# A change to a kernel

A Trainium2 kernel in raw Bass. Each change is traced through the code before it is run; then its result is given, and at the end why.

## The inputs

From the reference program:

~~~python
D_MODEL = 1024
BATCH = 1
SEQ = 256
DEPTH = 1
N_HEADS = 8
HEAD_DIM = 64
ATTN_WIDTH = N_HEADS * HEAD_DIM
CONV_WIDTH = D_MODEL // 2
CONV_KERNEL = 31
MOBA_BLOCK = 256
MOBA_TOPK = 3
Q_CHUNK = 64
D_FF = 4 * D_MODEL
EPS = 1e-6
IN_COLS = 3 * ATTN_WIDTH + 2 * CONV_WIDTH + 2 * D_MODEL
kernel_name = "hybrid_moba_conformer_conv_block"
_drawn_inputs = setup_inputs
def setup_inputs(seed: int = 0) -> dict:
    key = jax.random.key(seed)
    ks = jax.random.split(key, 20)
    n = jax.random.normal
    f = jnp.float32
    return {
        "x": n(ks[0], (BATCH, SEQ, D_MODEL), f),
        "g_mix": 1.0 + 0.02 * n(ks[1], (DEPTH, D_MODEL), f),
        "w_in": n(ks[2], (DEPTH, D_MODEL, IN_COLS), f) * D_MODEL ** -0.5,
        "b_glu": 0.02 * n(ks[3], (DEPTH, 2 * CONV_WIDTH), f),
        "w_dw": n(ks[4], (DEPTH, CONV_KERNEL, CONV_WIDTH), f) * CONV_KERNEL ** -0.5,
        "b_dw": 0.02 * n(ks[5], (DEPTH, CONV_WIDTH), f),
        "ln_g": 1.0 + 0.02 * n(ks[6], (DEPTH, CONV_WIDTH), f),
        "ln_b": 0.02 * n(ks[7], (DEPTH, CONV_WIDTH), f),
        "w_conv_pw": n(ks[8], (DEPTH, CONV_WIDTH, D_MODEL), f) * CONV_WIDTH ** -0.5,
        "b_conv_pw": 0.02 * n(ks[9], (DEPTH, D_MODEL), f),
        "w_attn_up": n(ks[10], (DEPTH, ATTN_WIDTH, D_MODEL), f) * ATTN_WIDTH ** -0.5,
        "w_out": n(ks[11], (DEPTH, D_MODEL, D_MODEL), f) * D_MODEL ** -0.5,
        "g_ffn": 1.0 + 0.02 * n(ks[12], (DEPTH, D_MODEL), f),
        "w_ff1": n(ks[13], (DEPTH, D_MODEL, D_FF), f) * D_MODEL ** -0.5,
        "w_ff2": n(ks[14], (DEPTH, D_FF, D_MODEL), f) * D_FF ** -0.5,
        "g_final": 1.0 + 0.02 * n(ks[15], (D_MODEL,), f),
    }
def setup_inputs(seed=0):
    import zlib
    import numpy as np
    out = dict(_drawn_inputs(seed))
    spreads = {}
    factors = {'g_mix': 6.01,
     'b_glu': 8.0,
     'b_dw': 12.966,
     'ln_g': 26.14,
     'ln_b': 26.5,
     'b_conv_pw': 18.977,
     'g_ffn': 8.832,
     'g_final': 8.102}
    for name, (base, spread) in spreads.items():
        noise = np.random.default_rng([zlib.crc32(name.encode()), seed]).standard_normal(out[name].shape)
        drawn = base * np.exp(spread * noise) if base else spread * noise
        out[name] = __import__('jax').numpy.asarray(drawn.astype(out[name].dtype))
    for name, factor in factors.items():
        out[name] = (out[name] * factor).astype(out[name].dtype)
    return out
~~~

## The kernel

This version passes the check below. Parts that the changes do not touch are left out, as marked.

~~~python
from contextlib import ExitStack
import concourse.bass as bass
from concourse import mybir
P = 128
T = 256
TT = T // P
D = 1024
KD = D // P
HEADS, HD = 8, 64
A = HEADS * HD
C = D // 2
CC = C // P
TAPS = 31
F = 4 * D
W = 512
HK = 4
EPS = 1e-6
SCALE = HD ** -0.5
MASKED = -1e30
SLOTS = 4
WARM = 9
AHEAD = 3
AHEAD_LOOP = 2
ORDER = [3, 4, 0, 1, 2, 5, 6, 7, 8]
UG, Q, K, V, GA, GC = 1, 2, 3, 4, 5, 7
U_ATTN = 2 * len(ORDER)
U_CONV = U_ATTN + 2
U_OUT = U_CONV + 2
U_FF = U_OUT + 4
FB = F // W
U_LOOP = U_FF + 2
U_LAST = U_LOOP + 4 * (FB - 1)
UNITS = U_LAST + 2
assert U_LOOP % SLOTS == 0
S_VEC = 1
GLU_AT = {2: 0, 4: 1}
S_QT, S_KT = 6, 8
S_ATT = 9
PAIRS = HEADS // 2
S_OLO = S_ATT + 6
S_BIAS = 14
S_LN = 16
S_SILU = U_ATTN
CONV = [(tap, c) for tap in range(1, 10) for c in (0, 1)]
CONV += [(tap, c) for tap in range(1, 10) for c in (2, 3)]
CONV += [(tap, c) for tap in range(10, TAPS) for c in range(4)]
CONV_AT = {2: 6, 3: 12, 4: 9, 5: 9, 6: 9, 7: 9, 8: 9, 9: 11, 10: 12, 11: 12, 12: 12, 13: 9, 14: 1}
assert len(CONV) == sum(CONV_AT.values()) == (TAPS - 1) * 4
F32 = mybir.dt.float32
F32R = mybir.dt.float32r
BF16 = mybir.dt.bfloat16
ALU = mybir.AluOpType
ACT = mybir.ActivationFunctionType
AX = mybir.AxisListType
V_BGLU, V_BDW, V_LNG, V_LNB, V_GFFN = 0, 8, 12, 16, 20
VROWS = 28
def conv_share(step):
    first = sum(CONV_AT[m] for m in CONV_AT if m < step)
    return range(first, first + CONV_AT.get(step, 0))
def conv_before(m):
    tap, c = CONV[m]
    return CONV.index((tap - 1, c)) if tap > 1 else None
def build(nc, x, g_mix, w_in, b_glu, w_dw, b_dw, ln_g, ln_b, w_conv_pw, b_conv_pw,
          w_attn_up, w_out, g_ffn, w_ff1, w_ff2, g_final, out):
# ... lines 65 to 72 left out
    def unit_source(n):
# ... lines 74 to 77 left out
        if n < U_OUT:
            v = wattn_v if n < U_CONV else wconv_v
            col = (n - U_ATTN) % 2
            return v[:, :, col * W:col * W + W]
# ... lines 82 to 85 left out
    def glu_source(n, part):
        b, half = divmod(n, 2)
        col = (ORDER[0] + part) * W + b * W // 2
        return win_v[:, HK * half:HK * half + HK, col:col + W // 2]
    with ExitStack() as ctx:
        def sb(name, shape, dt=F32):
            return ctx.enter_context(nc.sbuf_tensor(name, shape, dt))
        def sem(name):
            return ctx.enter_context(nc.semaphore(name))
# ... lines 95 to 109 left out
        PAD = TAPS - 1
# ... lines 111 to 131 left out
        ln_var = sb("ln_var", [P, TT])
        smax = sb("smax", [P, PAIRS, 4])
        nbias = sb("nbias", [P, PAIRS, 4])
        psums = sb("psums", [P, PAIRS, 4])
        rinv = sb("rinv", [P, PAIRS, 4])
        gmix_rows = o_t[0:KD, 2, 0:P]
        vec_rows = o_t[0:VROWS, 0, 0:P]
# ... lines 139 to 143 left out
        ps = ctx.enter_context(nc.psum_tensor("ps", [P, 8, W], F32))
        TB, SB0 = 4, 6
        def x_chunk(k):
            bank = (4, 5, 2, 3)[k // 2]
            return ps[:, bank, k % 2 * T:k % 2 * T + T]
        def tile_chunks(bank, t):
            return ps[:, bank + t, :].rearrange("p (c t) -> p c t", c=4)
        def o_pair():
            return ps[:, TB + 1, T:2 * T]
        def chunks(bank):
            return ps[:, bank:bank + 2, :].rearrange("p b n -> p (b n)").rearrange("p (c t) -> p c t", c=4)
# ... lines 155 to 169 left out
        const_made = sem("const_made")
        ident_made = sem("ident_made")
        vec_tr = sem("vec_tr")
        vec_made = sem("vec_made")
# ... lines 174 to 178 left out
        rstd_made = sem("rstd_made")
        evac = sem("evac")
        glu_tr = sem("glu_tr")
        glu_sig = sem("glu_sig")
# ... lines 183 to 194 left out
        qk_tr = sem("qk_tr")
        qk_made = sem("qk_made")
        scored = sem("scored")
        max_made = sem("max_made")
        nbias_made = sem("nbias_made")
        exp_made = sem("exp_made")
        p_tr = sem("p_tr")
        pt_made = sem("pt_made")
        pv_done = sem("pv_done")
        rinv_made = sem("rinv_made")
        norm_made = sem("norm_made")
        ot_made = sem("ot_made")
        o_hi = sem("o_hi")
        o_lo = sem("o_lo")
# ... lines 209 to 237 left out
        def raw_count(n):
            return 16 * (n // SLOTS + 2)
        @block.sync
        def _(sp):
            def load(n, source):
                if n >= SLOTS:
                    sp.wait_ge(lo_made, n - SLOTS + 1)
                sp.dma_start(raw[:, n % SLOTS], source).then_inc(raw_full[n % SLOTS], 16)
            def load_halves(n, rows, full):
                for part in range(2):
                    sp.dma_start(raw[:, n, rows, part * W // 2:(part + 1) * W // 2],
                                 glu_source(n, part)[:, rows]).then_inc(full, 16)
# ... lines 250 to 253 left out
            for n in range(1, U_LOOP):
                if n // 2 <= UG:
                    load_halves(n, slice(0, HK), raw_full[n])
                else:
                    load(n, unit_source(n))
                if n == 1:
# ... lines 260 to 271 left out
            with sp.Fori(0, FB - 1) as i:
                for j in range(4):
                    if j < 2:
                        source = wff1_v[:, HK * j:HK * j + HK, bass.ds(i * W + W, W)]
                    else:
                        source = wff2_v[bass.ds(i, 1), :, :, (j - 2) * W:(j - 1) * W].rearrange("f p c n -> p (f c) n")
                    sp.wait_ge(lo_made, i * 4 + (U_LOOP + j - SLOTS + 1))
# ... lines 279 to 286 left out
        def _(pool):
            nc.gpsimd.memset(ident[:], 0.0).then_inc(const_made, 1)
            pool.wait_ge(const_made, 1)
            nc.gpsimd.affine_select(out=ident[:], in_=ident[:], compare_op=ALU.not_equal, fill=1.0, base=0,
                                    pattern=[[-1, P]], channel_multiplier=1).then_inc(ident_made, 1)
            nc.gpsimd.memset(mask_b[:], 0.0).then_inc(const_made, 1)
            nc.gpsimd.memset(half_neg[:], -0.5).then_inc(const_made, 1)
# ... lines 294 to 297 left out
            nc.gpsimd.affine_select(out=mask_b[:], in_=mask_b[:], compare_op=ALU.is_ge, fill=MASKED, base=P,
                                    pattern=[[-1, T]], channel_multiplier=1).then_inc(ident_made, 1)
            pool.wait_ge(ident_made, 1)
            nc.gpsimd.tensor_copy(ident_b[:], ident[:]).then_inc(ident_made, 1)
            pool.wait_ge(const_made, 3)
            def inverse_root(k, source, count):
                pool.wait_ge(ms_made, count)
                n = source.shape[1]
                nc.gpsimd.tensor_tensor(rstd[:, k, 0:n], source, half_neg[:, 0:n], ALU.pow).then_inc(rstd_made, 1)
# ... lines 307 to 315 left out
        def _(act):
            act.dma_start(gmix_rows, g_mix.rearrange("l (c p) -> (l c) p", p=P)).then_inc(gmix_full, 16)
            def high(n):
                act.wait_ge(raw_full[n % SLOTS], raw_count(n))
                if n >= SLOTS:
                    act.wait_ge(used, n - SLOTS + 1)
                part = slice(0, HK) if n else slice(2, HK)
                nc.scalar.copy(w_hi[:, n % SLOTS, part], raw[:, n % SLOTS, part]).then_inc(hi_made, 1)
            act.wait_ge(zero_made, 1)
# ... lines 325 to 338 left out
            def take(b):
# ... lines 340 to 347 left out
                elif b == V:
                    dst, fn = v_nat[:], ACT.Copy
                else:
                    g, col = divmod(b - GA, 2)
                    dst, fn = gates[:, g, :, col * W:col * W + W], ACT.Sigmoid
                for t in range(TT):
                    last = nc.scalar.activation(dst[:, t], ps[:, bank + t], fn, scale=rstd[:, 0, t:t + 1])
                last.then_inc(evac, 1)
            def qk_out(i, bank):
                act.wait_ge(qk_tr, i + 1)
                nc.scalar.copy(qk_t[:, i], chunks(bank)).then_inc(qk_made, 1)
            def exps(p):
                act.wait_ge(nbias_made, p + 1)
                for h in range(2):
                    nc.scalar.activation(probs[:, 256 * h:256 * h + 256], ps[:, SB0 + h, 0:256], ACT.Exp,
                                         bias=nbias[:, p, h:h + 1], scale=SCALE, accum_out=psums[:, p, h:h + 1])
                for h in range(2):
                    last = nc.scalar.activation(probs[:, 512 + 128 * h:640 + 128 * h], ps[:, SB0 + h, 256:384],
                                                ACT.Exp, bias=nbias[:, p, 2 + h:3 + h], scale=SCALE,
                                                accum_out=psums[:, p, 2 + h:3 + h])
                last.then_inc(exp_made, 1)
            def normalise(p):
                act.wait_ge(rinv_made, p + 1)
                act.wait_ge(exp_made, p + 1)
                for h in range(2):
                    part = probs[:, 256 * h:256 * h + 256]
                    nc.scalar.activation(part, part, ACT.Copy, scale=rinv[:, p, h:h + 1])
                for h in range(2):
                    part = probs[:, 512 + 128 * h:640 + 128 * h]
                    last = nc.scalar.activation(part, part, ACT.Copy, scale=rinv[:, p, 2 + h:3 + h])
                last.then_inc(norm_made, 1)
            def o_out(p):
                act.wait_ge(pv_done, p + 1)
                nc.scalar.copy(o_t[:, p], o_pair()).then_inc(ot_made, 1)
            def probs_out(p):
                act.wait_ge(p_tr, p + 1)
                if p:
                    act.wait_ge(pv_done, p)
                nc.scalar.copy(probs_t[:], ps[:, TB:TB + 2, :].rearrange("p b n -> p (b n)")[:, 0:768]).then_inc(pt_made, 1)
            for n in range(U_LOOP):
# ... lines 388 to 412 left out
                if n < U_ATTN and n % 2 == 1 and n // 2 < GA:
                    take(n // 2)
                if S_ATT + 2 <= n < S_ATT + 2 + PAIRS:
                    o_out(n - S_ATT - 2)
                if S_ATT + 1 <= n <= S_ATT + PAIRS:
                    probs_out(n - S_ATT - 1)
                if S_ATT <= n < S_ATT + PAIRS:
                    exps(n - S_ATT)
                    normalise(n - S_ATT)
                if n == S_ATT + PAIRS - 1:
                    take(GA)
                if n < U_ATTN and n % 2 == 1 and n // 2 > GA:
                    take(n // 2)
                if n == S_OLO:
                    act.wait_ge(ot_made, PAIRS)
                    nc.scalar.copy(b_hi[:, 0:CC], o_t[:]).then_inc(o_hi, 1)
                if n == S_SILU:
# ... lines 430 to 442 left out
                if n in (U_OUT + 3, U_FF):
                    half = 0 if n == U_OUT + 3 else 1
                    act.wait_ge(h_tr, half + 1)
                    for c in range(4):
# ... lines 447 to 453 left out
            def cross_out(blocks, units):
                for half in range(2):
                    if half == 0:
                        act.wait_ge(ff1_half, blocks)
                    else:
                        act.wait_ge(used, units)
                    nc.scalar.copy(hid[:, 2 * half:2 * half + 2],
                                   ps[:, TB + 2 * half:TB + 2 * half + 2, T:2 * T]).then_inc(cross_made, 1)
            def hidden_high(dst, blocks):
                act.wait_ge(square_made, blocks)
                nc.scalar.copy(dst[:, 0:4], hid_sq).then_inc(f_hi, 1)
# ... lines 465 to 491 left out
        def _(dve):
            def low(n):
                dve.wait_ge(hi_made, n + 1)
                nc.vector.tensor_tensor(w_lo[:, n % SLOTS], raw[:, n % SLOTS], w_hi[:, n % SLOTS].bitcast(F32),
                                        ALU.subtract).then_inc(lo_made, 1)
# ... lines 497 to 518 left out
            def conv_products(step):
                for m in conv_share(step):
                    tap, c = CONV[m]
                    if tap == 1:
                        dve.wait_ge(conv_first, c + 1)
                    else:
                        dve.wait_ge(conv_step, conv_before(m) + 1)
                    w = tap * CC + c
                    nc.vector.scalar_tensor_tensor(out=conv[:, c], in0=z[:, c, tap:tap + T], scalar=dw[:, w:w + 1],
                                                   in1=conv[:, c], op0=ALU.mult, op1=ALU.add).then_inc(conv_step, 1)
            def row_max(p):
                dve.wait_ge(scored, p + 1)
                nc.vector.tensor_reduce(smax[:, p, 0:2], ps[:, SB0:SB0 + 2, 0:256], AX.X,
                                        ALU.max).then_inc(max_made, 1)
                nc.vector.tensor_reduce(smax[:, p, 2:4], ps[:, SB0:SB0 + 2, 256:384], AX.X,
                                        ALU.max).then_inc(max_made, 1)
                dve.wait_ge(max_made, 2 * p + 2)
                nc.vector.tensor_scalar(nbias[:, p], smax[:, p], -SCALE, None, ALU.mult).then_inc(nbias_made, 1)
            def inverse(p):
                dve.wait_ge(exp_made, p + 1)
                nc.vector.reciprocal(rinv[:, p], psums[:, p]).then_inc(rinv_made, 1)
            def tile_products(n, t):
                if t == 0:
                    dve.wait_ge(tile_done, n - U_CONV + 1)
                else:
                    dve.wait_ge(used, n + 1)
            for n in range(U_LOOP):
                if n in GLU_AT:
# ... lines 547 to 553 left out
                    dve.wait_ge(const_made, 4)
                if S_ATT <= n < S_ATT + PAIRS:
                    row_max(n - S_ATT)
                if n == S_LN:
                    dve.wait_ge(conv_tr, 1)
                    for t in range(TT):
                        nc.vector.bn_stats(stats[:, t], ps[:, TB + t]).then_inc(ln_chain, 1)
                    dve.wait_ge(ln_chain, TT)
                    for t in range(TT):
                        last = nc.vector.bn_aggr(mean_var[:, t], stats[:, t])
                    last.then_inc(zn_made, 1)
                    dve.wait_ge(zn_made, 1)
                    nc.vector.tensor_scalar(ln_var[:], mean_var[:, :, 1], EPS, None, ALU.add).then_inc(ms_made, 1)
                    dve.wait_ge(rstd_made, 2)
                    for t in range(TT):
                        nc.vector.tensor_scalar(zn[:, t], ps[:, TB + t], mean_var[:, t, 0:1], rstd[:, 1, t:t + 1],
                                                ALU.subtract, ALU.mult).then_inc(zn_made, 1)
                if n == S_SILU:
                    dve.wait_ge(zn_tr, 1)
                    for half in range(2):
                        dve.wait_ge(silu_sig, 2 * half + 2)
                        for c in (2 * half, 2 * half + 1):
                            nc.vector.tensor_scalar(silu_x[:, c], chunks(SB0)[:, c], vec[:, V_LNG + c:V_LNG + c + 1],
                                                    vec[:, V_LNB + c:V_LNB + c + 1], ALU.mult, ALU.add).then_inc(silu_lin, 1)
                        dve.wait_ge(silu_lin, 2 * half + 2)
                        pair = slice(2 * half, 2 * half + 2)
                        nc.vector.tensor_tensor(silu_x[:, pair], silu_x[:, pair], conv[:, pair], ALU.mult).then_inc(silu_made, 1)
                    for half in range(2):
                        pair = slice(2 * half, 2 * half + 2)
                        dve.wait_ge(cz_hi, half + 1)
                        nc.vector.tensor_tensor(b_lo[:, CC + 2 * half:CC + 2 * half + 2], silu_x[:, pair],
                                                b_hi[:, CC + 2 * half:CC + 2 * half + 2].bitcast(F32),
                                                ALU.subtract).then_inc(cz_lo, 1)
                if n in (U_ATTN, U_ATTN + 1):
                    col = n - U_ATTN
                    dve.wait_ge(used, n + 1)
                    dve.wait_ge(evac, len(ORDER))
                    for t in range(TT):
                        last = nc.vector.tensor_tensor(nat[:, t, col * W:col * W + W], ps[:, 2 * (1 - col) + t],
                                                       gates[:, 0, t, col * W:col * W + W], ALU.mult)
                    last.then_inc(m_attn, 1)
                if n in (U_CONV + 1, U_OUT):
                    col, bank = n - U_CONV - 1, (TB, SB0)[n - U_CONV - 1]
                    for t in range(TT):
                        dve.wait_ge(m_hi, 2 * col + t + 1)
                        tok = slice(t * P, t * P + P)
                        nc.vector.tensor_tensor(a_lo[:, 4 * col:4 * col + 4, tok], tile_chunks(bank, t),
                                                a_hi[:, 4 * col:4 * col + 4, tok].bitcast(F32),
                                                ALU.subtract).then_inc(m_lo, 1)
                if n in (U_CONV, U_CONV + 1):
                    col = n - U_CONV
                    dve.wait_ge(m_attn, col + 1)
                    for t in range(TT):
                        tile_products(n, t)
                        g = gates[:, 1, t, col * W:col * W + W]
                        nc.vector.tensor_tensor(g, ps[:, 2 * (1 - col) + t], g, ALU.mult).then_inc(m_conv, 1)
                        dve.wait_ge(m_conv, 2 * col + t + 1)
                        part = nat[:, t, col * W:col * W + W]
                        nc.vector.tensor_tensor(part, part, gates[:, 1, t, col * W:col * W + W], ALU.add).then_inc(merged, 1)
                if n in (U_OUT + 3, U_FF):
                    half = 0 if n == U_OUT + 3 else 1
                    for c in range(4):
                        k = 4 * half + c
                        dve.wait_ge(h_hi, k // 2 * 2 + 2)
                        nc.vector.scalar_tensor_tensor(out=b_lo[:, k], in0=chunks(2 - 2 * half)[:, c],
                                                       scalar=vec[:, V_GFFN + k:V_GFFN + k + 1],
                                                       in1=b_hi[:, k].bitcast(F32), op0=ALU.mult,
                                                       op1=ALU.subtract).then_inc(h_lo, 1)
                if n in (U_OUT + 2, U_OUT + 3):
                    col = n - U_OUT - 2
                    for t in range(TT):
                        tile_products(n, t)
                        part = res[:, t, col * W:col * W + W]
                        nc.vector.tensor_tensor(part, ps[:, 2 * (1 - col) + t], part, ALU.add).then_inc(res2, 1)
                if n == U_FF:
                    dve.wait_ge(sq_made, 2 * TT)
                    nc.vector.tensor_scalar(ms[:, 1], sq_sum[:, 1, 0:TT], 1.0 / D, EPS, ALU.mult, ALU.add).then_inc(ms_made, 1)
                    dve.wait_ge(ms_made, 3)
                    nc.vector.reciprocal(rsq[:], ms[:, 1]).then_inc(rsq_made, 1)
                if n + AHEAD < U_LOOP + AHEAD_LOOP:
                    low(n + AHEAD)
                if S_ATT <= n < S_ATT + PAIRS:
                    inverse(n - S_ATT)
                conv_products(n)
                if n == S_OLO:
                    dve.wait_ge(o_hi, 1)
                    nc.vector.tensor_tensor(b_lo[:, 0:CC], o_t[:], b_hi[:, 0:CC].bitcast(F32),
                                            ALU.subtract).then_inc(o_lo, 1)
            def hidden_sum(crosses):
                for half in range(2):
                    pair = slice(2 * half, 2 * half + 2)
                    dve.wait_ge(cross_made, crosses + (half + 1))
                    nc.vector.tensor_tensor(hid[:, pair], ps[:, TB + 2 * half:TB + 2 * half + 2, 0:T], hid[:, pair],
                                            ALU.add).then_inc(sum_made, 1)
            def hidden_square(blocks):
                dve.wait_ge(sum_made, blocks * 2)
                nc.vector.scalar_tensor_tensor(out=hid_sq, in0=hid, scalar=0.0, in1=hid, op0=ALU.max,
                                               op1=ALU.mult).then_inc(square_made, 1)
            def hidden_low(hi, lo, blocks):
                dve.wait_ge(f_hi, blocks)
                nc.vector.tensor_tensor(lo[:, 0:4], hid_sq, hi[:, 0:4].bitcast(F32), ALU.subtract).then_inc(f_lo, 1)
            hidden_sum(0)
            hidden_square(1)
            with dve.Fori(0, FB - 1) as i:
                for j in range(4):
                    slot = (j + AHEAD_LOOP) % SLOTS
                    dve.wait_ge(hi_made, i * 4 + (U_LOOP + j + AHEAD_LOOP + 1))
                    nc.vector.tensor_tensor(w_lo[:, slot], raw[:, slot], w_hi[:, slot].bitcast(F32),
                                            ALU.subtract).then_inc(lo_made, 1)
                    if j == 0:
                        hidden_low(a_hi, a_lo, i + 1)
                    if j == 1:
                        hidden_sum(i * 2 + 2)
                        dve.wait_ge(f_lo, i + 1)
                        hidden_square(i + 2)
            hidden_low(b_hi, b_lo, FB)
            dve.wait_ge(rsq_made, 1)
            dve.wait_ge(bc_full, 16)
            for t in range(TT):
                for col in range(2):
                    part = slice(col * W, col * W + W)
                    dve.wait_ge(ff_done, 2 * t + col + 1)
                    nc.vector.scalar_tensor_tensor(out=res[:, t, part], in0=ps[:, 2 * t + col], scalar=rsq[:, t:t + 1],
                                                   in1=res[:, t, part], op0=ALU.mult, op1=ALU.add).then_inc(y_made, 1)
                    dve.wait_ge(y_made, 2 * t + col + 1)
                    nc.vector.tensor_tensor(gates[:, 0, t, part], res[:, t, part], gfin_bc[:, part],
                                            ALU.mult).then_inc(y_scaled, 1)
                    dve.wait_ge(sq_made, 2 * TT + 2 * t + col + 1)
                    if col == 0:
                        nc.vector.tensor_scalar(sq_sum[:, 1, 2 + t:3 + t], sq_sum[:, 2, 2 * t:2 * t + 1], 1.0 / D, EPS,
                                                ALU.mult, ALU.add).then_inc(mean_part, 1)
                dve.wait_ge(mean_part, t + 1)
                nc.vector.scalar_tensor_tensor(out=ms[:, 2, t:t + 1], in0=sq_sum[:, 2, 2 * t + 1:2 * t + 2], scalar=1.0 / D,
                                               in1=sq_sum[:, 1, 2 + t:3 + t], op0=ALU.mult, op1=ALU.add).then_inc(ms_made, 1)
                dve.wait_ge(rstd_made, 3 + t)
                nc.vector.tensor_scalar(res[:, t, 0:W], gates[:, 0, t, 0:W], rstd[:, 3 + t, 0:1], None,
                                        ALU.mult).then_inc(out_made, 1)
        @block.tensor
        def _(pe):
            def transpose(dst, src):
                return nc.tensor.transpose(dst, src, ident[0:src.shape[0], 0:src.shape[0]])
            def transpose_chunks(bank, source):
                for c in range(4):
                    for t in range(TT):
                        last = transpose(chunks(bank)[:, c, t * P:t * P + P], source(t, c))
                return last
            def products(slot, k, hi, lo, bank, t, start, stop, low_sem=None):
                dst = ps[:, bank]
                tok = slice(t * P, t * P + P)
                nc.tensor.matmul(dst, lo[:, tok], w_hi[:, slot, k], start=start, stop=False)
                nc.tensor.matmul(dst, hi[:, tok], w_hi[:, slot, k], start=False, stop=False)
                if low_sem is not None:
                    pe.wait_ge(low_sem, 1)
                return nc.tensor.matmul(dst, hi[:, tok], w_lo[:, slot, k], start=False, stop=stop)
            def weights(n):
                pe.wait_ge(hi_made, n + 1)
                pe.wait_ge(lo_made, n + 1)
            def unit(n, hi, lo, first, bank, start, stop, between=None, place=HK - 1, tiles=False):
                weights(n)
                for t in range(TT):
                    for k in range(HK):
                        last = products(n % SLOTS, k, hi[:, first + k], lo[:, first + k], bank(t), t,
                                        start and k == 0, stop and k == HK - 1)
                        if tiles and t == 0 and k == HK - 1:
                            last.then_inc(tile_done, 1)
                        if t == 0 and k == place and between is not None:
                            between()
                last.then_inc(used, 1)
            pe.wait_ge(zero_made, 1)
            for _ in range(WARM):
                nc.tensor.matmul(ps[:, 0], zero_b[:, 0:P], zero_b[:], start=True, stop=True)
            pe.wait_ge(ident_made, 1)
            pe.wait_ge(gmix_full, 16)
            transpose(ps[:, SB0, 0:KD], gmix_rows).then_inc(gmix_tr, 1)
            for t in range(TT):
                pe.wait_ge(x_full[t], 16)
                for k in range(KD):
                    last = transpose(x_chunk(k)[:, t * P:t * P + P], res[:, t, k * P:k * P + P])
                    if t == TT - 1 and k % 2 == 1:
                        last.then_inc(x_tr, 1)
            for k in range(HK):
                if k == 0:
                    pe.wait_ge(first_hi, 1)
                    pe.wait_ge(xt_lo, 2)
                if k == 2:
                    pe.wait_ge(xt_lo, 4)
                    weights(0)
                for t in range(TT):
                    last = products(0, k, a_hi[:, k], a_lo[:, k], t, t, k == 0, False,
                                    first_lo if k == 0 and t == 0 else None)
            last.then_inc(used, 1)
            def scores(p):
                for s, at, keys in ((1, 0, 256), (0, 256, 128)):
                    for h in range(2):
                        rows = slice(HD * h, HD * h + HD)
                        nc.tensor.matmul(ps[:, SB0 + h, at:at + keys], qk_t[rows, 0, p, s * P:s * P + P],
                                         qk_t[rows, 1, p, 0:keys], start=True, stop=False)
                    for h in range(2):
                        last = nc.tensor.matmul(ps[:, SB0 + h, at + keys - P:at + keys], ident_b[:], mask_b[:, P:T],
                                                start=False, stop=True)
                last.then_inc(scored, 1)
            def probs_transposed(p):
                pe.wait_ge(norm_made, p + 1)
                if p:
                    pe.wait_ge(pt_made, p)
                if p > 1:
                    pe.wait_ge(ot_made, p - 1)
                for h in range(2):
                    for blk, at in enumerate((512 + P * h, 256 * h, 256 * h + P)):
                        o = (3 * h + blk) * P
                        last = transpose(ps[:, TB + o // W, o % W:o % W + P], probs[:, at:at + P])
                last.then_inc(p_tr, 1)
            def values(p):
                pe.wait_ge(pt_made, p + 1)
                if p:
                    pe.wait_ge(ot_made, p)
                for kb in range(2):
                    for h in range(2):
                        head = slice(HD * (2 * p + h), HD * (2 * p + h) + HD)
                        at = 3 * h * P + 2 * P * kb
                        last = nc.tensor.matmul(o_pair()[HD * h:HD * h + HD, kb * P:T], v_nat[:, kb, head],
                                                probs_t[:, at:at + T - kb * P], start=kb == 0, stop=kb == 1)
                last.then_inc(pv_done, 1)
            def glu_transposed(hb):
                pe.wait_ge(vec_made, 2)
                pe.wait_ge(evac, hb + 1)
                for c in (2 * hb, 2 * hb + 1):
                    for part in range(2):
                        for t in range(TT):
                            col = hb * W + part * (W // 2) + c % 2 * P
                            last = transpose(ps[:, TB + c, part * T + t * P:part * T + t * P + P], nat[:, t, col:col + P])
                    last.then_inc(glu_tr, 1)
            for n in range(1, U_ATTN):
                b, half = divmod(n, 2)
                if n == 1:
                    pe.wait_ge(xt_lo, KD)
                if half == 0 and b >= 2:
                    pe.wait_ge(evac, b - 1)
                unit(n, a_hi, a_lo, HK * half, lambda t: 2 * (b % 2) + t, half == 0, half == 1,
                     (lambda: glu_transposed(GLU_AT[n])) if n in GLU_AT else None)
                if n == S_VEC:
                    pe.wait_ge(vec_full, 16 * 6)
                    transpose(ps[:, SB0 + 1, 0:VROWS], vec_rows)
                    transpose(ps[:, SB0 + 1, P:P + TAPS * CC], dw_rows).then_inc(vec_tr, 1)
                if n == S_QT:
                    pe.wait_ge(evac, Q + 1)
                    pe.wait_ge(z_made, CC)
                    transpose_chunks(TB, lambda t, c: nat[:, t, c * P:c * P + P]).then_inc(qk_tr, 1)
                if n == S_KT:
                    pe.wait_ge(evac, K + 1)
                    transpose_chunks(SB0, lambda t, c: nat[:, t, W + c * P:W + c * P + P]).then_inc(qk_tr, 1)
                if S_ATT <= n < S_ATT + PAIRS:
                    if n == S_ATT:
                        pe.wait_ge(qk_made, 2)
                        pe.wait_ge(ident_made, 3)
                    else:
                        pe.wait_ge(exp_made, n - S_ATT)
                    scores(n - S_ATT)
                if S_ATT + 1 <= n <= S_ATT + PAIRS:
                    probs_transposed(n - S_ATT - 1)
                if S_ATT + 2 <= n < S_ATT + 2 + PAIRS:
                    if n == S_ATT + 2:
                        pe.wait_ge(evac, V + 1)
                    values(n - S_ATT - 2)
                if n == S_LN:
                    pe.wait_ge(conv_step, (TAPS - 1) * CC)
                    pe.wait_ge(ot_made, PAIRS)
                    for t in range(TT):
                        for c in range(CC):
                            last = transpose(ps[:, TB + t, c * P:c * P + P], conv[:, c, t * P:t * P + P])
                    last.then_inc(conv_tr, 1)
            def zn_transposed():
                pe.wait_ge(zn_made, 1 + TT)
                transpose_chunks(SB0, lambda t, c: zn[:, t, c * P:c * P + P]).then_inc(zn_tr, 1)
            def merged_transposed(col, bank):
                for t in range(TT):
                    pe.wait_ge(merged, 2 * col + t + 1)
                    for c in range(4):
                        last = transpose(tile_chunks(bank, t)[:, c], nat[:, t, col * W + c * P:col * W + c * P + P])
                    last.then_inc(m_tr, 1)
            def res_transposed(col):
                pe.wait_ge(res2, 2 * col + 2)
                transpose_chunks(2 - 2 * col, lambda t, c: res[:, t, col * W + c * P:col * W + c * P + P]).then_inc(h_tr, 1)
            for col in range(2):
                pe.wait_ge(o_lo, 1)
                pe.wait_ge(evac, len(ORDER) - 1 + col)
                unit(U_ATTN + col, b_hi, b_lo, 0, lambda t: 2 * (1 - col) + t, True, True,
                     zn_transposed if U_ATTN + col == S_SILU else None)
            pe.wait_ge(bias_hi, 1)
            pe.wait_ge(bias_split, 1)
            pe.wait_ge(const_made, 5)
            for col in range(2):
                pe.wait_ge(m_attn, col + 1)
                for t in range(TT):
                    nc.tensor.matmul(ps[:, 2 * (1 - col) + t], ones[:], bias_rows[:, col * W:col * W + W],
                                     start=True, stop=False)
                pe.wait_ge(cz_lo, 2)
                unit(U_CONV + col, b_hi, b_lo, CC, lambda t: 2 * (1 - col) + t, False, True,
                     (lambda: merged_transposed(0, TB)) if col == 1 else None, tiles=True)
            for half in range(2):
                for col in range(2):
                    if half == 0:
                        pe.wait_ge(m_lo, 2)
                        pe.wait_ge(merged, 2 * col + 2)
                    else:
                        pe.wait_ge(m_lo, 4)
                    unit(U_OUT + 2 * half + col, a_hi, a_lo, HK * half, lambda t: 2 * (1 - col) + t, half == 0, half == 1,
                         ((lambda: merged_transposed(1, SB0)) if half == 0 and col == 0 else
                          (lambda: res_transposed(0)) if half == 1 and col == 1 else None),
                         place=1 if half == 1 else HK - 1, tiles=True)
            def up(slot, j, between=None, place=0, sums=None):
                for c in range(4):
                    cols = slice(c * P, c * P + P)
                    if sums is not None and c % 2 == 0:
                        pe.wait_ge(sum_made, sums + (c // 2 + 1))
                    for k in range(HK):
                        kk = HK * j + k
                        nc.tensor.matmul(ps[:, TB + c], w_hi[:, slot, k, cols], b_both[:, kk].rearrange("p a t -> p (a t)"),
                                         start=kk == 0, stop=False)
                        last = nc.tensor.matmul(ps[:, TB + c, 0:T], w_lo[:, slot, k, cols], b_hi[:, kk],
                                                start=False, stop=kk == KD - 1)
                    if j == 1 and c == 1:
                        last.then_inc(ff1_half, 1)
                    if c == place and between is not None:
                        between()
                last.then_inc(used, 1)
            for half in range(2):
                pe.wait_ge(h_lo, 4 * half + 4)
                weights(U_FF + half)
                up((U_FF + half) % SLOTS, half, (lambda: res_transposed(1)) if half == 0 else None)
            def hidden_block(i, first):
                for j in range(4):
                    pe.wait_ge(hi_made, i * 4 + (U_LOOP + j + 1))
                    pe.wait_ge(lo_made, i * 4 + (U_LOOP + j + 1))
                    if j < 2:
                        up(j, j, sums=i * 2 if j == 0 else None)
                        continue
                    if j == 2:
                        pe.wait_ge(f_lo, i + 1)
                    for t in range(TT):
                        for k in range(HK):
                            last = products(j, k, a_hi[:, k], a_lo[:, k], 2 * t + j - 2, t, first and k == 0, False)
                    last.then_inc(used, 1)
            hidden_block(0, True)
            with pe.Fori(1, FB - 1) as i:
                hidden_block(i, False)
            weights(U_LAST + 1)
            pe.wait_ge(f_lo, FB)
            for t in range(TT):
                for col in range(2):
                    for k in range(HK):
                        last = products(col, k, b_hi[:, k], b_lo[:, k], 2 * t + col, t, False, k == HK - 1)
                    last.then_inc(ff_done, 1)
_INS = ['x', 'g_mix', 'w_in', 'b_glu', 'w_dw', 'b_dw', 'ln_g', 'ln_b', 'w_conv_pw', 'b_conv_pw',
        'w_attn_up', 'w_out', 'g_ffn', 'w_ff1', 'w_ff2', 'g_final']
_OUTS = [((1, 256, 1024), 'float32')]
def kernel(**inputs):
    import numpy as _np
    import concourse.bacc as _bacc
    from concourse import mybir as _mybir
    from concourse.bass_utils import run_bass_kernel_spmd as _run
    nc = _bacc.Bacc("TRN2", target_bir_lowering=False, num_devices=1)
    arrays, args = {}, []
    for name in _INS:
        a = _np.ascontiguousarray(inputs[name])
        arrays[f"in_{name}_dram"] = a
        args.append(nc.dram_tensor(f"in_{name}_dram", a.shape, _mybir.dt.from_np(a.dtype), kind="ExternalInput").ap())
    for i, (shape, dtype) in enumerate(_OUTS):
        dt = _mybir.dt.from_np(_np.dtype(dtype))
        args.append(nc.dram_tensor(f"out_{i}_dram", shape, dt, kind="ExternalOutput").ap())
    build(nc, *args)
    r = _run(nc, [arrays], core_ids=[0])
    got = tuple(r.results[0][f"out_{i}_dram"] for i in range(len(_OUTS)))
    return got[0]
~~~

## The check

Each version is built for the chip and then run in the instruction-level simulator with its race detector on. The run must end, and the outputs must be finite and agree with the reference within bounds. A version can fail by a data race, a semaphore race, a deadlock, NaN or inf, wrong values, a read of memory that it has not written, or a refusal by the build. The simulator fills memory that was never written with NaN and refuses most reads of bytes that still belong to an earlier tile.

## Change 1, to the kernel above

~~~diff
--- before.py
+++ after.py
@@ -757,7 +757,7 @@
                 if p:
                     pe.wait_ge(pt_made, p)
                 if p > 1:
-                    pe.wait_ge(ot_made, p - 1)
+                    pe.wait_ge(ot_made, p if p < PAIRS - 1 else p - 1)
                 for h in range(2):
                     for blk, at in enumerate((512 + P * h, 256 * h, 256 * h + P)):
                         o = (3 * h + blk) * P
@@ -802,18 +802,20 @@
                 if n == S_KT:
                     pe.wait_ge(evac, K + 1)
                     transpose_chunks(SB0, lambda t, c: nat[:, t, W + c * P:W + c * P + P]).then_inc(qk_tr, 1)
+                if n == S_ATT + 2:
+                    pe.wait_ge(evac, V + 1)
+                if n == S_ATT:
+                    pe.wait_ge(qk_made, 2)
+                    pe.wait_ge(ident_made, 3)
+                if S_ATT + 2 <= n < S_ATT + PAIRS:
+                    values(n - S_ATT - 2)
                 if S_ATT <= n < S_ATT + PAIRS:
-                    if n == S_ATT:
-                        pe.wait_ge(qk_made, 2)
-                        pe.wait_ge(ident_made, 3)
-                    else:
+                    if n > S_ATT:
                         pe.wait_ge(exp_made, n - S_ATT)
                     scores(n - S_ATT)
                 if S_ATT + 1 <= n <= S_ATT + PAIRS:
                     probs_transposed(n - S_ATT - 1)
-                if S_ATT + 2 <= n < S_ATT + 2 + PAIRS:
-                    if n == S_ATT + 2:
-                        pe.wait_ge(evac, V + 1)
+                if S_ATT + PAIRS <= n < S_ATT + 2 + PAIRS:
                     values(n - S_ATT - 2)
                 if n == S_LN:
                     pe.wait_ge(conv_step, (TAPS - 1) * CC)
~~~

### Trace

1. The diff.
- Hunk 1, `probs_transposed`: for p > 1 the `ot_made` threshold becomes `p if p < PAIRS - 1 else p - 1`. With PAIRS = 4 this gives p=2 → 2 (was 1) and p=3 → 2 (unchanged). p = 0 and 1 still wait on nothing there. Banks TB, TB+1 = 4, 5.
- Hunk 2a: the wait `evac >= V + 1` at n = 11 moves ahead of everything in the attention group; the waits `qk_made >= 2` and `ident_made >= 3` at n = 9 move out of the `if`.
- Hunk 2b: `values(n - 11)` for n = 11, 12 moves ahead of `scores` and `probs_transposed`. It touches bank 5 columns 256:512, `probs_t`, `v_nat`, `pv_done`.
- Hunk 2c: `scores` waits `exp_made` only for n > 9.
- Hunk 2d: the trailing `values` keeps only n = 13, 14.

2. TensorE order before and after.
Before: n=9 scores(0); n=10 scores(1), pT(0); n=11 scores(2), pT(1), values(0); n=12 scores(3), pT(2), values(1); n=13 pT(3), values(2); n=14 values(3).
After: n=11 values(0), scores(2), pT(1); n=12 values(1), scores(3), pT(2); n=13 and 14 as before.
Each values(0..3) still runs exactly once, so `pv_done` still ends at 4.

3. ScalarE order, from the printed loop. n=9: take(V), exps(0), normalise(0). n=10: probs_out(0), exps(1), normalise(1). n=11: o_out(0), probs_out(1), exps(2), normalise(2). n=12: o_out(1), probs_out(2), exps(3), normalise(3), take(GA). n=13: o_out(2), probs_out(3), take(6). n=14: o_out(3). Lines 388 to 412 and part of `take` are left out; they are not guessed at.

4. Does values(0) at n=11 have its inputs? It waits `pt_made >= 1`, which comes from probs_out(0) at ScalarE n=10, behind `p_tr >= 1` from pT(0) at TensorE n=10. `v_nat` is covered by the moved `pe.wait_ge(evac, V + 1)`, which precedes it: take(V) runs at n=9. values(1) at n=12 waits `pt_made >= 2` (probs_out(1)) and `ot_made >= 1` (o_out(0)). Both input chains close.

5. Can the new order deadlock? values(1) needs `pt_made` 2, so probs_out(1) needs `p_tr` 2 (pT(1), n=11, already issued) and `pv_done` 1 (values(0), issued). pT(2) now needs `ot_made` 2, so o_out(1) needs `pv_done` 2, from values(1), issued before it at n=12. o_out(1) is behind exps(2), which needs `nbias_made` 3, DVE row_max(2), `scored` 3 from scores(2) at n=11: issued. normalise(2) needs `rinv_made` 3 from DVE inverse(2) at n=11. row_max(3) needs `scored` 4, behind values(1), whose needs are all from step 11 or earlier. pT(3) needs `ot_made` 2 only; asking for 3 would have waited on values(2), which follows it, and the ternary avoids that. No cycle appears in the printed lines.

6. Is `probs_t` overwritten while being read? probs_out(p) waits `pv_done >= p`: probs_out(1) waits for values(0), probs_out(2) for values(1). Every reader is finished before the next write. `probs` is also safe: exps(p) on ScalarE follows probs_out(p-1), which waited `p_tr >= p`.

7. Score banks SB0, SB0+1 (6, 7): scores(2) waits `exp_made >= 2`, and exps(1) itself depended on `nbias_made`, which follows row_max(1). Unchanged. The n=9 waits `qk_made` and `ident_made` still precede scores(0), since n=9 has no `values`.

8. Bank 5 bits and data. pT(p) fills 6 × 128 = 768 columns: bank 4 entirely, bank 5 columns 0:256. `o_pair()` is bank 5 columns 256:512. values(p) has finished its two-step group before pT(p+1) is issued, and a transpose clears bits in the bank but leaves other columns' data. So the o values are not overwritten by pT; the bytes are disjoint. What remains is access to one bank by two engines.

9. Who reads bank 5 while pT writes it? Invariant in the earlier order: before pT(p), the newest values issued is p-2, its reader is o_out(p-2), and `ot_made >= p-1` covers it, with nothing to cover at p = 0, 1. In the new order the newest values before pT(1) is values(0), before pT(2) values(1), before pT(3) values(1). The required thresholds are therefore 1, 2, 2. The code gives none, 2, 2.

10. Is p = 1 closed by some other line? pT(1) waits `norm_made >= 2`, reached by normalise(1) at ScalarE n=10, and `pt_made >= 1`, reached by probs_out(0) at n=10. Both come before o_out(0) in ScalarE's stream (n=11). Between values(0) and pT(1) stand only scores(2) and its `exp_made >= 2`, also from ScalarE n=10. The wait `if p > 1` skips p = 1. `ot_made >= 1` is first waited on TensorE by values(1) at n=12, after pT(1).
In the other direction, o_out(0) waits `pv_done >= 1` only, raised by values(0), which precedes pT(1); it does not wait `p_tr >= 2`. So ScalarE's read of `ps[:, 5, 256:512]` over 128 partitions and TensorE's transpose writes to `ps[:, 5, 0:256]` over 128 partitions are unordered.

11. Does the disjointness of columns excuse it? The Trainium skill on PSUM says two engines touching one bank × quadrant at once raise PSUM_COLLISION, even at disjoint columns, and that guarding must be by bank and quadrant. Here all four quadrants of bank 5 are shared. Scores(2) between them may space the accesses in time (its matmuls stream about 1280 columns), but that spacing is no dependency, and omitted ScalarE work before o_out(0) can only delay the read toward the write. The retained `ot_made` wait for p > 1 protects this very bank and nothing else.

12. Remaining pairs. values(1) writes bank 5 after `pt_made >= 2` and `ot_made >= 1`: closed. pT(2) after `pt_made >= 2` and `ot_made >= 2`: closed. n=13: pT(3) has `pt_made >= 3`, `ot_made >= 2`; values(2) has the same; probs_out(3) waits `pv_done >= 3`: closed. values(3) waits `pt_made >= 4` and `ot_made >= 3`. S_LN's transposes into banks 4, 5 wait `ot_made >= PAIRS`. Semaphore increments keep single producers, so no threshold becomes ambiguous.

13. Weighing. Inputs, shapes and finite values look sound, and no deadlock is found. One fault stands: pT(1) against o_out(0) in bank 5 with no ordering in either direction. The expected first failure is a race report of the bank-conflict kind. The residual doubt is whether the detector counts an unordered same-bank pair on disjoint columns when their simulated times do not meet.

Verdict before the run: it fails with a data race (chance of passing: 14 in 100).

### Result

The version failed with a data race.

~~~text
PsumBankConflict: PSUM bank conflict (core 0): Activation READ(ps) and the earlier PE WRITE(ps) both use PSUM bank 5, partitions 0-31, and nothing orders them: the earlier instruction is PE instruction #388 and engine Activation is only synchronized with PE instructions through #374.
Prior Instruction I-1527 :  PE Matmult out=[dt.float32@ps_set+2688:[[4096, 128], [1, 128]]] in=[dt.float32@ident_set:[[128, 128], [1, 128]], dt.float32@probs_set+384:[[768, 128], [1, 128]]] start_tensor_calc=True stop_tensor_calc=True is_transpose=True tile_size=(128, 128) tile_position=(0, 0)  update:S[p_tr]++1
Current Instruction I-340 : ACT TensorCopy wait:S[pv_done]>=1 out=[dt.float32@o_t_set:[[1024, 128], [1, 256]]] in=[dt.float32@ps_set+2816:[[4096, 128], [1, 256]]]  update:S[ot_made]++1
~~~

## Trying a fix

Step 10 found this fault: PE #388 is the last transpose of `probs_transposed(1)`, I-340 is `o_out(0)`, and `pv_done` 1 orders only PE through #374. The repair can supply `ot_made >= 1` at p = 1, and the skipping guard `if p > 1` is the place for that.

~~~diff
--- before.py
+++ after.py
@@ -757,5 +757,5 @@
                 if p:
                     pe.wait_ge(pt_made, p)
-                if p > 1:
+                if p:
                     pe.wait_ge(ot_made, p if p < PAIRS - 1 else p - 1)
                 for h in range(2):
~~~

The thresholds become 1, 2, 2 for p = 1, 2, 3, so each transpose group follows the `o_out` read of the newest `values`. The new risk is a deadlock: `o_out(0)` needs only `pv_done` 1, already issued, but left-out ScalarE lines precede it at n = 11. They likely need no TensorE work after `unit(11)`. No semaphore count changes, and the other bank 5 pairs are already ordered, so passing is likely. Chance of passing: 93 in 100.

The patched version passed the check.

The run confirms that the patched version passes, with no deadlock; it was not run on a chip. The patch cures the fault by ordering the read before the write. It gives up the overlap of `o_out(0)` with `probs_transposed(1)`, bank 4 transposes included; the wait could stand before the first bank 5 transpose instead. The forecast's "likely need no TensorE work after `unit(11)`" guesses at left-out lines. No run tested a hunk alone.

## Why change 1 failed

The deciding rule, from the Trainium skill's PSUM page and the message, is that two engines on one bank × quadrant need ordering, even at disjoint columns. Before the change `values(0)` came after `probs_transposed(1)`, so `pv_done >= 1` covered those transposes, and `ot_made >= p - 1` protected the read from the next ones. A chip could be harmed: if the accesses overlap it raises `PSUM_COLLISION` and the read may return wrong data. That overlap was not run.

The trace in hindsight. Steps 9 and 10 decided it. Step 8 is false in "values(p) has finished its two-step group before pT(p+1) is issued": for p = 2, pT(3) precedes `values(2)` at n = 13, and issue order alone claims no finish. The finding does not depend on it. Step 11's remark that omitted ScalarE work "can only delay the read" rests on left-out lines. The 1280 columns recount correctly. The result settles step 13's doubt as to the columns: the checker reports the unordered pair although they are disjoint. The message gives no times, so it does not show whether the two accesses met in simulated time. The patched version's pass agrees with step 9's thresholds 1, 2, 2.

To carry over. When a PSUM reader's producer is moved ahead of other TensorE writes to the same bank and quadrant, recompute for each trip, the first included, how the read is ordered against those writes, and check that waits put one before the other, in either direction, even if the columns differ.
